# A change to a kernel

A Trainium2 kernel in raw Bass. Each change is traced through the code before it is run; then its result is given, and at the end why.

## The inputs

From the reference program:

~~~python
D_MODEL = 2048
BATCH = 1
SEQ = 256
DEPTH = 1
DIFF_HEADS = 8
DIFF_D = 64
NSA_HEADS = 8
NSA_KV = 2
NSA_GROUP = NSA_HEADS // NSA_KV
NSA_DK = 128
NSA_DV = 128
CMP_LEN = 32
CMP_STRIDE = 16
CMP_HIDDEN = 256
SLC_LEN = 64
SLC_TOPK = 16
WINDOW = 512
N_BUCKETS = 32
MAX_DISTANCE = 128
D_FF = 5632
CONV_W = 3
Q_BLOCK = 128
EPS = 1e-6
NEG = -1e30
FORCE = 1e30
TINY = 1e-30
DIFF_QK = DIFF_HEADS * 2 * DIFF_D
DIFF_V = DIFF_HEADS * 2 * DIFF_D
NSA_Q = NSA_HEADS * NSA_DK
NSA_K = NSA_KV * NSA_DK
NSA_V = NSA_KV * NSA_DV
N_GATES = NSA_HEADS * 3
SPLIT_SIZES = (DIFF_QK, DIFF_QK, DIFF_V, NSA_Q, NSA_K, NSA_V, NSA_K, NSA_V, NSA_K, NSA_V, N_GATES)
IN_COLS = 2 * DIFF_QK + DIFF_V + NSA_Q + 3 * (NSA_K + NSA_V) + N_GATES
MIX_WIDTH = DIFF_HEADS * 2 * DIFF_D + NSA_HEADS * NSA_DV
ATTN_WIDTH = D_MODEL // 2
HEAD_DIM = 64
N_Q_HEADS = ATTN_WIDTH // HEAD_DIM
N_KV_HEADS = 2
GROUP = N_Q_HEADS // N_KV_HEADS
KV_WIDTH = N_KV_HEADS * HEAD_DIM
WINDOW_2 = 128
BLOCK = 128
def setup_inputs(seed=0):
    out = dict(first_inputs(seed))
    for name, value in second_inputs(seed + 1).items():
        if name != "x":
            out[name + "_2"] = value
    return out
def setup_inputs(seed=0):
    import zlib
    import numpy as np
    out = dict(_drawn_inputs(seed))
    spreads = {}
    factors = {'lambda_q2': 8.0,
     'cmp_pos_k': 8.0,
     'conv_b': 5.884,
     'rnn_lb_logits_2': 8.0,
     'rnn_norm_gain_2': 3.908}
    for name, (base, spread) in spreads.items():
        noise = np.random.default_rng([zlib.crc32(name.encode()), seed]).standard_normal(out[name].shape)
        drawn = base * np.exp(spread * noise) if base else spread * noise
        out[name] = __import__('jax').numpy.asarray(drawn.astype(out[name].dtype))
    for name, factor in factors.items():
        out[name] = (out[name] * factor).astype(out[name].dtype)
    return out
~~~

## The kernel

This version passes the check below. Parts that the changes do not touch are left out, as marked.

~~~python
import math
import numpy as np
import concourse.bass as bass
from concourse import mybir
from contextlib import ExitStack
F32 = mybir.dt.float32
F32R = mybir.dt.float32r
ALU = mybir.AluOpType
ACT = mybir.ActivationFunctionType
AX = mybir.AxisListType
P = 128
D = 2048
S = 256
TT = S // P
# ... lines 15 to 24 left out
NC = (S - CMP_LEN) // CMP_STRIDE + 1
# ... lines 26 to 31 left out
HA, HR = 16, 8
C_QA, C_KA, C_VA, C_QR, C_FR, C_IR, C_GR = 0, 1024, 1152, 1280, 2304, 3328, 4352
# ... lines 34 to 69 left out
def shape_constants():
# ... lines 71 to 94 left out
    keep = np.zeros((P, 8, P), np.float32)
    u, t = i[:, None], i[None, :]
    for n, ln in enumerate(LEVELS):
# ... lines 98 to 100 left out
        keep[:, n, :] = same & (u % (2 * ln) < ln) & (t % (2 * ln) >= ln)
    sums[:, 7, :] = u > t
    sums[:, 8, :] = u <= t
    keep[:, 7, :] = u == t
    c["sums"] = sums
    c["keep"] = keep
# ... lines 107 to 109 left out
def build(nc, w, out, scratch):
    G = plan()
    ctx = ExitStack()
    sems = {}
    def ev(name):
        if name not in sems:
            sems[name] = ctx.enter_context(nc.semaphore(name))
        return sems[name]
    with ctx:
        def sb(name, shape, dt=F32, on=ctx):
            return on.enter_context(nc.sbuf_tensor(name, shape, dt))
        stage = sb("stage", [P, STAGES, TILE])
        whi = sb("whi", [P, SPLITS, TILE], F32R)
        wlo = sb("wlo", [P, SPLITS, TILE], F32R)
        x = sb("x", [P, TT, D])
        ident = sb("ident", [P, P])
        grow = sb("grow", [P, D])
        cols = sb("cols", [P, 96])
        posT = sb("posT", [P, 2, CMP_LEN])
        convT = sb("convT", [P, 4, 2 * F1 // P])
        small = sb("small", [P, 24])
        hstat = sb("hstat", [P, 3, 16])
        lbs = sb("lbs", [P, 48])
        half = sb("half", [P, 1])
        parts = sb("parts", [P, TT, 8])
        stat = sb("stat", [P, 2, 16])
        here = ExitStack()
        actT = sb("actT", [P, KC, 2 * S], F32R, here)
        here.close()
        mixer1 = ExitStack()
        QT = sb("QT", [P, 32, S], F32, mixer1)
        proj = sb("proj", [P, TT, IN1], F32, mixer1)
        bias = sb("bias", [P, 16, SK], F32, mixer1)
        work = sb("work", [P, 3072], F32, mixer1)
        gates = sb("gates", [P, TT, GATES], F32, mixer1)
        part = sb("part", [P, 2, HID], F32, mixer1)
        stack = sb("stack", [P, 32], F32, mixer1)
        mixer1.close()
        scores = work[:, 0:4 * SK].rearrange("p (a m k) -> p a m k", a=2, m=2)
        probs = work[:, 4 * SK:6 * SK].rearrange("p (a k) -> p a k", a=2)
        probsT = work[:, 6 * SK:8 * SK].rearrange("p (a k) -> p a k", a=2)
        flat = proj[:, :, :].rearrange("p t n -> p (t n)")
        hankel = grow[:, :].rearrange("p (h j) -> p h j", h=8)
        vecs = flat[:, 8192:8192 + 6 * P].rearrange("p (r j) -> p r j", r=6)
        lamv = work[:, 0:256].rearrange("p (a c) -> p a c", a=4)
        tab = work[0:NB_BUCKETS, 512:528]
        hot = work[0:NB_BUCKETS, 1024:1024 + SK]
        flip = work[:, 1536:1664]
        urow = work[0:16, 2048:2048 + SK]
        blocks = grow[:, :].rearrange("p (v l g c) -> p v l g c", v=2, l=CMP_LEN, g=NKV)
        w2 = proj[:, 0, C_KC:C_KC + 512].rearrange("p (v a n) -> p v a n", v=2, a=2)
        hid = proj[:, 1, C_KC:C_KC + 4 * 32].rearrange("p (v a c) -> p v a c", v=2, a=2)
        kcT = proj[:, 1, C_KC + 128:C_KC + 128 + 32]
        vc = proj[0:NC, 1, C_KC + 192:C_KC + 192 + NKV * P].rearrange("p (g d) -> p g d", g=NKV)
        pcs = proj[:, 0, C_DK:C_DK + HN * TT * NC].rearrange("p (h t c) -> p h t c", h=HN, t=TT)
        keepc = proj[:, 0, C_DK + 256:C_DK + 256 + 2 * TT * NC].rearrange("p (a t c) -> p a t c", a=2, t=TT)
        cst = proj[:, 0, C_DK + 384:C_DK + 384 + 3 * HN * TT].rearrange("p (a h t) -> p a h t", a=3, h=HN)
        pcT = probs[0:NC, :, 0:P]
        mixer2 = ExitStack()
        QT2 = sb("QT2", [P, 32, S], F32, mixer2)
        proj2 = sb("proj2", [P, TT, IN2], F32, mixer2)
        far = sb("far", [P, SK], F32, mixer2)
        scores2 = sb("scores2", [P, 2, SK], F32, mixer2)
        probsT2 = sb("probsT2", [P, 2, SK], F32, mixer2)
        sinks = sb("sinks", [P, 2, HA], F32, mixer2)
        sums = sb("sums", [P, 9, P], F32, mixer2)
        keep = sb("keep", [P, 8, P], F32, mixer2)
# ... lines 177 to 183 stand in the diff
        fac = fackf[:, 0, :, :]
        kf = fackf[:, 1, :, :]
        attm = proj2[:, 0, C_QR:C_QR + 1024].rearrange("p (l t) -> p l t", l=8)
        qf = proj2[:, 1, C_QR:C_QR + 1024].rearrange("p (l t) -> p l t", l=8)
        sig_q = logf[:, :, :, :].rearrange("p t h k -> p (t h k)").rearrange("p (h s) -> p h s", h=HR)
        lnf = fackf[:, :, :, :].rearrange("p a l t -> p (a l t)").rearrange("p (h s) -> p h s", h=HR)
        sig_g = fackf[:, :, :, :].rearrange("p a l t -> p a (l t)")
        ffn = ExitStack()
        sb("actT_place", [P, KC, 2 * S], F32R, ffn)
        yacc = sb("yacc", [P, TT, D], F32, ffn)
        both = ExitStack()
        gT1 = sb("gT1", [P, 24, 2 * S], F32R, both)
        pre = sb("pre", [P, 4, S + 2], F32, both)
        both.close()
        gT2 = sb("gT2", [P, 32, 2 * S], F32R, ffn)
        ffn.close()
        diag = yacc[:, 0, 0:TT * P].rearrange("p (t q) -> p t q", t=TT)
        lowsum = grow[:, 0:4 * S].rearrange("p (a s) -> p a s", a=4)
        post = grow[:, 4 * S:8 * S].rearrange("p (a s) -> p a s", a=4)
        PS = ctx.enter_context(nc.psum_tensor("PS", [P, 8, 512], F32))
        ln = {"dve": 0, "act": 0, "pool": 0}
        def then(eng, name, ins):
            ln[name] += 1
            ins.then_inc(ev("self_" + name), 1)
            eng.wait_ge(ev("self_" + name), ln[name])
        GAIN = {"n1": 0, "n2": 16, "n3": 32, "n4": 48, "attn": 64, "subln": 72, "rnn": 73, "one": 74}
        C_LB = 76
        def gain_of(turn, c):
            if turn == "mix1":
                at = GAIN["subln"] if c < HD else GAIN["one"]
            elif turn == "mix2":
                at = GAIN["attn"] + c if c < 8 else GAIN["rnn"]
            else:
                at = GAIN[turn] + c
            return cols[:, at:at + 1]
        def src_of(turn, t, c):
            if turn == "mix1":
                at = C_DQ + c * P if c < HD else C_NQ + (c - HD) * P
                return proj[:, t, at:at + P]
            if turn == "mix2":
                at = C_QA + c * P if c < 8 else C_IR + (c - 8) * P
                return proj2[:, t, at:at + P]
            return x[:, t, c * P:(c + 1) * P]
        WT = {"in1": (w["w_in"][0], 0), "out1": (w["w_out"][0], 0),
              "down1a": (w["w_down"][0], 0), "down1b": (w["w_down"][0], 24),
              "in2": (w["w_in_2"][0], 0), "out2": (w["w_out_2"][0], 0),
              "down2a": (w["w_down_2"][0], 0), "down2b": (w["w_down_2"][0], 32)}
        UP = {"up1a": (w["w_up"][0], 0, F1, 256), "up1b": (w["w_up"][0], 12 * 256, F1, 256),
              "up2a": (w["w_up_2"][0], 0, 256, 512), "up2b": (w["w_up_2"][0], 8 * 512, 256, 512)}
        PAIRS = {"in1": 5, "out1": 2, "down1a": 2, "down1b": 0, "in2": 5, "out2": 2, "down2a": 2, "down2b": 2}
        WIDTH = {("in1", 11): GATES, ("in2", 10): 256}
        def width(name, b):
            return WIDTH.get((name, b), NW)
        def used(n):
            return n + SPLITS
        def tok_order(eng, name, tile, take, before, defer, extra, ahead):
            g, pairs = G[name], PAIRS[name]
            T = g.tiles
            def one(i, b, base, prev):
                for j in range(T):
                    if not (b == 0 and j < AHEAD and prev is None and before is None):
                        tile(i, b, j, base + j)
                    if j == SPLITS - 1:
                        if prev is not None and take is not None:
                            take(*prev)
                        if prev is None and before is not None:
# ... lines 250 to 329 left out
        def _(pool):
# ... lines 331 to 362 left out
            for v in range(2):
                for g in range(NKV):
                    for a in range(2):
                        src = QT[:, 24 + 2 * v + g, 16 * a:16 * a + 16 * NC].rearrange("p (c b) -> p b c", b=16)
                        add = posT[:, v, 16 * a:16 * a + 16].rearrange("p (b o) -> p b o", o=1).broadcast_to((P, 16, NC))
                        pool.tensor_tensor(blocks[:, v, 16 * a:16 * a + 16, g, 0:NC], src, add, ALU.add).then_inc(ev("blocks_done"), 1)
# ... lines 369 to 383 left out
            pool.dma_start(sinks[:, 0, :], w["attn_sinks_2"][0:1, :].broadcast_to((P, HA))).then_inc(ev("mix2_in"), 16)
            pool.dma_start(sums[:, :, :], w["sums"]).then_inc(ev("mix2_in"), 16)
            pool.dma_start(keep[:, :, :], w["keep"]).then_inc(ev("mix2_in"), 16)
# ... lines 387 to 414 left out
        def _(act):
# ... lines 416 to 574 left out
            for n in range(HD * TT):
                h, t = n // TT, n % TT
                last = nc.scalar.activation(work[:, n * P:(n + 1) * P], proj[:, t, C_DQ + h * P:C_DQ + (h + 1) * P], ACT.Square,
                                            accum_out=hstat[:, 0, n:n + 1])
            last.then_inc(ev("hssq"), 1)
            split_turned("mix1")
            tok("out1", "squares", then_first="up1a")
            squares_of_x(1)
            split_turned("n2")
            last_up = feat("up1a", True)
            last_down = tok("down1a", yacc, before=last_up, defer=True)
            last_up = feat("up1b", True, before=last_down)
            tok("down1b", "squares of sums", before=last_up, then_first="in2")
            squares_of_x(2)
            split_turned("n3")
            tok("in2", proj2)
            for m, n in enumerate(TURN2):
                if m % 2 == 0:
                    act.wait_ge(ev("qt2_mm"), m + 1)
                    nc.scalar.activation(QT2[:, 2 * n:2 * n + 2, :].rearrange("p c s -> p (c s)"), PS[:, m % 8, :], ACT.Copy,
                                         scale=64 ** -0.5 if n < 4 else 1.0).then_inc(ev("qt2_a"), 1)
            act.wait_ge(ev("qt2_a"), 7)
            act.wait_ge(ev("qt2_d"), 6)
            nc.scalar.activation(sig_q, QT2[:, 16:24, :], ACT.Sigmoid).then_inc(ev("sig"), 1)
            nc.scalar.activation(QT2[:, 24:32, :], QT2[:, 24:32, :], ACT.Sigmoid).then_inc(ev("sig"), 1)
            nc.scalar.activation(sig_g, proj2[:, :, C_GR:C_GR + 1024], ACT.Sigmoid).then_inc(ev("sig"), 1)
            act.wait_ge(ev("f_done"), 1)
            nc.scalar.activation(lnf, QT2[:, 24:32, :], ACT.Ln).then_inc(ev("ln_done"), 1)
            for n in range(4):
                act.wait_ge(ev("logf_mm"), n + 1)
                nc.scalar.activation(logf[:, n // 2, 4 * (n % 2):4 * (n % 2) + 4, :].rearrange("p a b -> p (a b)"),
                                     PS[:, n, :], ACT.Copy).then_inc(ev("logf_out"), 1)
            def window_exp(s):
                if s < HA:
                    act.wait_ge(ev("max2"), s + 1)
                    for q, (lo, hi) in enumerate(((0, P), (P, SK))):
                        nc.scalar.activation(scores2[:, s % 2, lo:hi], scores2[:, s % 2, lo:hi], ACT.Exp,
                                             bias=stat[:, s % 2, q:q + 1], accum_out=stat[:, s % 2, 4 + q:5 + q])
                    nc.scalar.activation(stat[:, s % 2, 6:8], stat[:, s % 2, 0:2], ACT.Exp,
                                         bias=sinks[:, 0, s:s + 1]).then_inc(ev("exp2"), 1)
            def window_turned(s):
                if 2 <= s < HA + 2:
                    act.wait_ge(ev("pt_mm2"), s - 1)
                    if s >= 4:
                        act.wait_ge(ev("pv_mm2"), s - 3)
                    nc.scalar.activation(probsT2[:, s % 2, :], PS[:, 7, 0:SK], ACT.Copy).then_inc(ev("pt_out2"), 1)
            def cross_out(h):
                act.wait_ge(ev("cross_mm"), h + 1)
                if h >= 1:
                    act.wait_ge(ev("o_mm"), 2 * h)
                nc.scalar.activation(crossT[:, :], PS[:, 4, 0:P], ACT.Copy).then_inc(ev("cross_out"), 1)
            def o_out(n):
                h, t = n // TT, n % TT
                act.wait_ge(ev("o_mm"), n + 1)
                nc.scalar.activation(proj2[:, t, C_FR + h * P:C_FR + (h + 1) * P], PS[:, 5, 0:P], ACT.Copy)
                nc.scalar.activation(PS[:, 5, P:2 * P], PS[:, 5, 0:P], ACT.Square, accum_out=hstat[:, 0, n:n + 1])\
                    .then_inc(ev("o_out"), 1)
            NR = HR * TT
            def decays(n):
                act.wait_ge(ev("exps_mm"), n + 1)
                if n >= 1:
                    act.wait_ge(ev("qf"), n)
                    act.wait_ge(ev("kf"), n)
                nc.scalar.activation(fac.rearrange("p a b -> p (a b)"), PS[:, 0:2, :].rearrange("p a b -> p (a b)"),
                                     ACT.Exp).then_inc(ev("fac"), 1)
            decays(0)
            for n in range(NR + 3):
                window_turned(n)
                if 1 <= n <= NR and (n - 1) % TT == 1:
                    cross_out((n - 1) // TT)
                if n >= 3:
                    o_out(n - 3)
                if n + 1 < NR:
                    decays(n + 1)
                window_exp(n)
            first_tiles("out2")
            act.wait_ge(ev("o_out2"), HA)
            act.wait_ge(ev("o_out"), NR)
            for t in range(TT):
                last = nc.scalar.activation(squares[t][:, 0:1024], proj2[:, t, C_QA:C_QA + 1024],
                                            ACT.Square, accum_out=small[:, t:t + 1])
            last.then_inc(ev("ssq"), 1)
            split_turned("mix2")
            tok("out2", "squares", then_first="up2a")
            squares_of_x(3)
            split_turned("n4")
            last_up = feat("up2a", False)
            last_down = tok("down2a", yacc, before=last_up, defer=True)
            last_up = feat("up2b", False, before=last_down)
            tok("down2b", "squares of sums", before=last_up)
        @block.vector
        def _(dve):
            def first_tiles(name):
                n = G[name].first
                for j in range(AHEAD):
                    dve.wait_ge(ev("hi_done"), n + j + 1)
                    nc.vector.tensor_tensor(wlo[:, j, :], stage[:, j, :], whi[:, j, :].bitcast(F32), ALU.subtract)\
                        .then_inc(ev("lo_done"), 1)
            def tok(name, add, before=None, extra=None, then_first=None):
                g = G[name]
                def tile(i, b, j, n):
                    s = b * g.tiles + j
                    wd = TC * (width(name, b) if i is None else NW)
                    dve.wait_ge(ev("hi_done"), n + 1)
                    nc.vector.tensor_tensor(wlo[:, s % SPLITS, 0:wd], stage[:, s % STAGES, 0:wd],
                                            whi[:, s % SPLITS, 0:wd].bitcast(F32), ALU.subtract).then_inc(ev("lo_done"), 1)
                def take(i, b):
                    col, nb, bank, wd = place(name, i, b)
                    if add:
                        dve.wait_ge(ev("tile_used"), used((nb + 1) * g.tiles + g.first))
                        for t in range(TT):
                            last = nc.vector.tensor_tensor(yacc[:, t, span(col, wd)], PS[:, 4 * g.turned + 2 * bank + t, 0:wd],
                                                           yacc[:, t, span(col, wd)], ALU.add)
                        last.then_inc(ev("acc_free"), 1)
                    dve.wait_ge(ev("grow_in"), 16 * (NORMED[name] + 1))
                    dve.wait_ge(ev("part"), nb + (4 * NORMED[name] + 1))
                    for t in range(TT):
                        src = yacc[:, t, span(col, wd)] if add else PS[:, 2 * bank + t, 0:wd]
                        last = nc.vector.tensor_tensor(yacc[:, t, span(col, wd)], src, grow[:, span(col, wd)], ALU.mult)
                    if not add:
                        last.then_inc(ev("acc_free"), 1)
                tok_order(dve, name, tile, take if name in NORMED else None, before, False, extra,
                          None if then_first is None else lambda: first_tiles(then_first))
            def feat(name, conv, before=None):
                g = G[name]
                gT = gT1 if conv else gT2
                def tiles(i, js):
                    for j in js:
                        dve.wait_ge(ev("hi_done"), i * FT + (g.first + j + 1))
                        nc.vector.tensor_tensor(wlo[:, j % SPLITS, :], stage[:, j, :], whi[:, j % SPLITS, :].bitcast(F32),
                                                ALU.subtract).then_inc(ev("lo_done"), 1)
                def join(i, s):
                    dve.wait_ge(ev("low_out"), i + (g.acc + 1))
                    to = pre[:, :, 2:2 + S] if conv else lowsum
                    nc.vector.tensor_tensor(to, PS[:, 4 * (s ^ g.turned):4 * (s ^ g.turned) + 4, 0:S], lowsum, ALU.add).then_inc(ev("pre_done"), 1)
                def taps(i):
                    for tap, name_ in ((1, "tap_mid"), (0, "conv_done")):
                        if tap:
                            dve.wait_ge(ev("tap"), i * 4 + 4 * (g.acc + 1))
                        else:
                            dve.wait_ge(ev("tap_mid"), i + (g.acc + 1))
                        for a in range(4):
                            f = i * 2 + (2 * (g.acc if name == "up1b" else 0) + a % 2 + F1 // P * (a // 2))
                            last = nc.vector.scalar_tensor_tensor(post[:, a, :], pre[:, a, tap:tap + S],
                                                                  convT[:, tap, span(f, 1)], post[:, a, :],
                                                                  ALU.mult, ALU.add)
# ... lines 721 to 760 left out
            def mean_square(k, src, dst, count, ready, n):
                dve.wait_ge(ev(ready), n)
                nc.vector.tensor_scalar(dst, src, 1.0 / count, EPS, ALU.mult, ALU.add).then_inc(ev("var"), 1)
            def root_of_x(k, n):
                dve.wait_ge(ev("ssq"), k)
                me(nc.vector.tensor_reduce(small[:, 0:2], parts[:, :, 4:6], AX.X, ALU.add))
                nc.vector.tensor_scalar(small[:, 2:4], small[:, 0:2], 1.0 / D, EPS, ALU.mult, ALU.add).then_inc(ev("var"), 1)
# ... lines 768 to 777 left out
            def residual(name, n):
                dve.wait_ge(ev("part"), 4 * NORMED[name] + 4)
                me(nc.vector.tensor_reduce(small[:, 0:2], parts[:, :, 0:4], AX.X, ALU.add))
                nc.vector.tensor_scalar(small[:, 2:4], small[:, 0:2], 1.0 / D, EPS, ALU.mult, ALU.add).then_inc(ev("var"), 1)
                dve.wait_ge(ev("rstd"), n)
                for k in range(2 * TT):
                    t, half_ = k // 2, slice((k % 2) * 1024, (k % 2 + 1) * 1024)
                    nc.vector.scalar_tensor_tensor(x[:, t, half_], yacc[:, t, half_], small[:, 4 + t:5 + t], x[:, t, half_],
                                                   ALU.mult, ALU.add).then_inc(ev("resid"), 1)
            def me(ins):
                then(dve, "dve", ins)
# ... lines 789 to 798 left out
            me(nc.vector.tensor_copy(cols[:, 0:74], PS[:, 7, 0:74]))
            me(nc.vector.tensor_scalar(cols[:, 72:73], cols[:, 72:73], 1.0 - LAM_INIT, None, ALU.mult))
            me(nc.vector.memset(cols[:, 74:75], 1.0))
            me(nc.vector.tensor_copy(cols[:, C_LB:C_LB + 16], PS[:, 7, 74:90]))
# ... lines 803 to 805 left out
            me(nc.vector.tensor_tensor(lamv[:, 0:2, :], lamv[:, 0:2, :], lamv[:, 2:4, :], ALU.mult))
            me(nc.vector.tensor_tensor(lbs[:, 32:40], cols[:, C_LB:C_LB + 8], cols[:, C_LB + 8:C_LB + 16], ALU.max))
            nc.vector.tensor_tensor(lbs[:, 0:8], cols[:, C_LB:C_LB + 8], lbs[:, 32:40], ALU.subtract)
            nc.vector.tensor_tensor(lbs[:, 8:16], cols[:, C_LB + 8:C_LB + 16], lbs[:, 32:40], ALU.subtract)
            nc.vector.tensor_reduce(small[:, 8:10], lamv[:, 0:2, :], AX.X, ALU.add).then_inc(ev("lam_dot"), 1)
# ... lines 811 to 815 left out
            me(nc.vector.tensor_tensor(small[:, 12:13], small[:, 11:12], small[:, 10:11], ALU.subtract))
            me(nc.vector.tensor_scalar(small[:, 12:13], small[:, 12:13], LAM_INIT, None, ALU.subtract))
            me(nc.vector.tensor_tensor(lbs[:, 32:40], lbs[:, 16:24], lbs[:, 24:32], ALU.add))
            me(nc.vector.reciprocal(lbs[:, 32:40], lbs[:, 32:40]))
            me(nc.vector.tensor_tensor(lbs[:, 32:40], lbs[:, 16:24], lbs[:, 32:40], ALU.mult))
            me(nc.vector.tensor_scalar(lbs[:, 40:48], lbs[:, 32:40], -1.0, 1.0, ALU.mult, ALU.add))
# ... lines 822 to 840 left out
            def masked(src, k, op):
# ... lines 842 to 844 left out
                me(last)
# ... lines 846 to 850 left out
            def compressed_scores(s):
                if s == 9:
# ... lines 853 to 855 left out
                    masked(pcs, 1, ALU.add)
                    me(nc.vector.tensor_reduce(flat_h[:, 0, :], flat_p, AX.X, ALU.max))
                    nc.vector.tensor_tensor(flat_p, flat_p, wide(0), ALU.subtract).then_inc(ev("cmp_shift"), 1)
            def compressed_probs(s):
                if s == 10:
# ... lines 861 to 863 left out
                    me(nc.vector.tensor_reduce(flat_h[:, 1, :], flat_p, AX.X, ALU.add))
                    me(nc.vector.tensor_scalar(flat_h[:, 1, :], flat_h[:, 1, :], TINY, None, ALU.max))
                    me(nc.vector.reciprocal(flat_h[:, 1, :], flat_h[:, 1, :]))
                    gate0 = gates[:, :, :].rearrange("p t (h b) -> p h t b", b=3)[:, :, :, 0]
                    me(nc.vector.tensor_tensor(cst[:, 2, :, :], cst[:, 1, :, :], gate0, ALU.mult))
                    nc.vector.tensor_tensor(flat_p, flat_p, wide(2), ALU.mult).then_inc(ev("cmp_probs"), 1)
            def front(s):
# ... lines 871 to 876 left out
                me(nc.vector.tensor_tensor(scores[:, s % 2, 0:maps, :], PS[:, 2 * (s % 2):2 * (s % 2) + maps, 0:SK], b, ALU.add))
                nm = stat[:, s % 2, 0:4].rearrange("p (m q) -> p m q", q=2)
                nc.vector.tensor_reduce(nm[:, 0:maps, 0], scores[:, s % 2, 0:maps, 0:P], AX.X, ALU.max, negate=True)
                nc.vector.tensor_reduce(nm[:, 0:maps, 1], scores[:, s % 2, 0:maps, P:SK], AX.X, ALU.max, negate=True)\
                    .then_inc(ev("max1"), 1)
            def weigh(s):
# ... lines 883 to 885 left out
                me(nc.vector.reciprocal(st[:, 8:8 + k], st[:, 4:4 + k]))
                if s < HD:
                    me(nc.vector.tensor_scalar(st[:, 10:12], st[:, 10:12], small[:, 12:13], None, ALU.mult))
# ... lines 889 to 893 left out
                    me(last)
                    for q, (lo, hi) in enumerate(((0, P), (P, SK))):
                        last = nc.vector.scalar_tensor_tensor(probs[:, s % 2, lo:hi], scores[:, s % 2, 1, lo:hi],
                                                              st[:, 10 + q:11 + q], probs[:, s % 2, lo:hi],
                                                              ALU.mult, ALU.add)
# ... lines 899 to 903 left out
            def take_out(s):
# ... lines 905 to 916 left out
                else:
                    nc.vector.tensor_tensor(at[1], o[:, 2, :], at[1], ALU.add).then_inc(ev("self_dve"), 1)
                    nc.vector.scalar_tensor_tensor(at[0], o[:, 0, :], wt[:, 0:1], at[0], ALU.mult, ALU.add)
                dve.wait_ge(ev("self_dve"), ln["dve"])
                nc.vector.scalar_tensor_tensor(at[mine], o[:, mine, :], wt[:, mine:mine + 1], at[mine], ALU.mult, ALU.add)\
# ... lines 922 to 944 left out
            me(nc.vector.memset(pre[:, :, 0:2], 0.0))
            root_of_x(2, 4)
            split_turned("n2")
            last_up = feat("up1a", True)
            tok("down1a", False, before=last_up)
            last_up = feat("up1b", True, before=nothing)
            dve.wait_ge(ev("acc_free"), 2 + G["down1b"].acc)
            tok("down1b", True, before=last_up, then_first="in2")
            residual("down1b", 5)
            root_of_x(3, 6)
            split_turned("n3")
            tok("in2", False)
            dve.wait_ge(ev("acc_free"), 2 + G["in2"].acc + G["in2"].blocks)
            for v in range(NKV):
                src = proj2[:, :, C_KA + v * 64:C_KA + (v + 1) * 64]
                for u in range(2):
                    last = nc.vector.tensor_copy(kdup[:, :, v, u, :], src)
            last.then_inc(ev("kdup"), 1)
            for m, n in enumerate(TURN2):
                if m % 2:
                    dve.wait_ge(ev("qt2_mm"), m + 1)
                    nc.vector.tensor_scalar(QT2[:, 2 * n:2 * n + 2, :].rearrange("p c s -> p (c s)"), PS[:, m % 8, :],
                                            64 ** -0.5 if n < 4 else 1.0, None, ALU.mult).then_inc(ev("qt2_d"), 1)
            dve.wait_ge(ev("sig"), 1)
            me(nc.vector.tensor_tensor(QT2[:, 16:24, :], QT2[:, 16:24, :], sig_q, ALU.mult))
            dve.wait_ge(ev("sig"), 2)
            for h in range(HR):
                f = QT2[:, 24 + h, :]
                nc.vector.tensor_scalar(f, f, lbs[:, 40 + h:41 + h], lbs[:, 32 + h:33 + h], ALU.mult, ALU.add)
            dve.wait_ge(ev("sig"), 3)
            gr = proj2[:, :, C_GR:C_GR + 1024]
            nc.vector.tensor_tensor(gr, gr, sig_g, ALU.mult).then_inc(ev("f_done"), 1)
            dve.wait_ge(ev("ln_done"), 1)
            nc.vector.tensor_scalar(QT2[:, 24:32, :], QT2[:, 24:32, :], -1.0, 1.0, ALU.mult, ALU.add).then_inc(ev("key_done"), 1)
            dve.wait_ge(ev("mix2_in"), 64)
            me(nc.vector.tensor_scalar(sinks[:, 1, :], sinks[:, 0, :], -1.0, None, ALU.mult))
            def front2(s):
                dve.wait_ge(ev("log_mm2"), s + 1)
                if s >= 2:
                    dve.wait_ge(ev("pt_mm2"), s - 1)
                slope = -(2.0 ** (-8.0 * (s + 1) / HA))
                me(nc.vector.scalar_tensor_tensor(scores2[:, s % 2, :], far[:, :], slope, PS[:, 6, 0:SK], ALU.mult, ALU.add))
                st = stat[:, s % 2, :]
                nc.vector.tensor_reduce(st[:, 0:1], scores2[:, s % 2, 0:P], AX.X, ALU.max, negate=True)
                me(nc.vector.tensor_reduce(st[:, 1:2], scores2[:, s % 2, P:SK], AX.X, ALU.max, negate=True))
                nc.vector.tensor_scalar(st[:, 0:2], st[:, 0:2], sinks[:, 1, s:s + 1], None, ALU.min).then_inc(ev("max2"), 1)
            def weigh2(s):
                dve.wait_ge(ev("exp2"), s + 1)
                st = stat[:, s % 2, :]
                me(nc.vector.tensor_tensor(st[:, 4:6], st[:, 4:6], st[:, 6:8], ALU.add))
                me(nc.vector.reciprocal(wsum[:, s % 4, :], st[:, 4:6]))
            def take_out2(s):
                dve.wait_ge(ev("pv_mm2"), s + 1)
                for t in range(TT):
                    last = nc.vector.tensor_scalar(proj2[:, t, C_QA + s * 64:C_QA + (s + 1) * 64],
                                                   PS[:, 7, SK + t * 64:SK + (t + 1) * 64], wsum[:, s % 4, t:t + 1], None, ALU.mult)
                last.then_inc(ev("o_out2"), 1)
            wsum = lbs[:, 0:8].rearrange("p (s t) -> p s t", s=4)
            NR = HR * TT
            for n in range(NR + 2):
                if n < NR:
                    h, t = n // TT, n % TT
                    dve.wait_ge(ev("fac"), n + 1)
                    if n >= 1:
                        dve.wait_ge(ev("att_mm"), n)
                    q = QT2[:, 16 + h, t * P:(t + 1) * P].rearrange("p (o t) -> p o t", o=1).broadcast_to((P, 8, P))
# ... lines 1011 to 1020 stand in the diff
                    weigh2(n - 1)
                if n >= 2:
                    take_out2(n - 2)
            first_tiles("out2")
            mean_square(0, small[:, 0:2], small[:, 2:4], 1024, "ssq", 4)
            dve.wait_ge(ev("o_out"), NR)
            mean_square(0, hstat[:, 0, :], hstat[:, 1, :], P, "o_out", NR)
            dve.wait_ge(ev("rstd"), 7)
            for t in range(TT):
                o = proj2[:, t, C_QA:C_QA + 1024]
                nc.vector.tensor_scalar(o, o, small[:, 4 + t:5 + t], None, ALU.mult).then_inc(ev("mixed2"), 1)
            dve.wait_ge(ev("rstd"), 8)
            r = hstat[:, 2, :].rearrange("p (h t o) -> p h t o", t=TT, o=1)
            for t in range(TT):
                g = proj2[:, t, C_GR:C_GR + 1024].rearrange("p (h d) -> p h d", h=HR)
                me(nc.vector.tensor_tensor(g, g, r[:, :, t, :].broadcast_to((P, HR, P)), ALU.mult))
                nc.vector.tensor_tensor(proj2[:, t, C_IR:C_IR + 1024], proj2[:, t, C_FR:C_FR + 1024],
                                        proj2[:, t, C_GR:C_GR + 1024], ALU.mult).then_inc(ev("mixed2"), 1)
            split_turned("mix2")
            tok("out2", False, then_first="up2a")
            residual("out2", 9)
            root_of_x(5, 10)
            split_turned("n4")
            last_up = feat("up2a", False)
            tok("down2a", False, before=last_up)
            last_up = feat("up2b", False, before=nothing)
            dve.wait_ge(ev("acc_free"), 2 + G["down2b"].acc)
            tok("down2b", True, before=last_up)
            residual("down2b", 11)
        @block.tensor
        def _(pe):
            def tok(name, lhs, up=None, turned=None, extra=None):
                g, pairs = G[name], PAIRS[name]
                T = g.tiles
                def one(i, b, base):
                    _, nb, bank, wd = place(name, i, b)
                    pe.wait_ge(ev("acc_free"), nb + (g.acc + 1))
                    for j in range(T):
                        if turned is not None and b == 0:
                            pe.wait_ge(ev("actlo_" + turned), max(4, TC * (j + 1)))
                        if up is not None and b == 0 and j == T - (2 if up.startswith("up2") else 1):
                            pe.wait_ge(ev("g_lo"), 1 + G[up].acc + G[up].blocks)
                        s = (b * T + j) % SPLITS
                        pe.wait_ge(ev("lo_done"), base + (j + 1 + STAGES))
                        for c in range(TC):
                            k = TC * j + c
                            h, l = whi[:, s, c * wd:(c + 1) * wd], wlo[:, s, c * wd:(c + 1) * wd]
                            for t in range(TT):
                                o = PS[:, 4 * g.turned + 2 * bank + t, 0:wd]
                                ah, al = lhs[:, k, t * P:(t + 1) * P], lhs[:, k, S + t * P:S + (t + 1) * P]
                                nc.tensor.matmul(o, ah, h, start=k == 0, stop=False)
                                nc.tensor.matmul(o, ah, l, start=False, stop=False)
                                last = nc.tensor.matmul(o, al, h, start=False, stop=k == TC * T - 1)
                        last.then_inc(ev("tile_used"), 1)
                if up is not None:
                    pe.wait_ge(ev("pre_done"), 1 + G[up].acc + G[up].blocks)
                    pe.wait_ge(ev("g_lo"), G[up].acc + G[up].blocks)
                if pairs:
                    with pe.Fori(0, pairs) as i:
                        for b in range(2):
                            one(i, b, i * (2 * T) + (g.first + b * T))
                for b in range(2 * pairs, g.blocks):
                    if extra is not None:
                        extra(b)
                    one(None, b, g.first + b * T)
            def feat(name, down=None, turned=None):
# ... lines 1087 to 1254 left out
            for m, n in enumerate(TURN2):
                if m >= 8:
                    pe.wait_ge(ev("qt2_d" if m % 2 else "qt2_a"), (m - 8) // 2 + 1)
                for c in range(2):
                    for t in range(TT):
                        if n == 4:
                            src = kdup[:, t, c, :, :].rearrange("p u d -> p (u d)")
                        else:
                            at = C_QA + (2 * n + c) * P if n < 4 else C_QR + (2 * n + c - 16) * P
                            src = proj2[:, t, at:at + P]
                        last = nc.tensor.transpose(PS[:, m % 8, c * S + t * P:c * S + (t + 1) * P], src, ident[:, :])
                last.then_inc(ev("qt2_mm"), 1)
            pe.wait_ge(ev("qt2_a"), 7)
            pe.wait_ge(ev("qt2_d"), 6)
            pe.wait_ge(ev("ln_done"), 1)
            pe.wait_ge(ev("f_done"), 1)
            for n in range(4):
                for k in range(4):
                    h, t = 4 * (n % 2) + k, n // 2
                    last = nc.tensor.transpose(PS[:, n, k * P:(k + 1) * P], lnf[:, h, t * P:(t + 1) * P], ident[:, :])
                last.then_inc(ev("logf_mm"), 1)
            pe.wait_ge(ev("logf_out"), 4)
            def window_scores(s):
                if s >= 1:
                    pe.wait_ge(ev("max2"), s)
                rows = slice(64 * (s % 2), 64 * (s % 2) + 64)
                q, k = QT2[rows, s // 2, :], QT2[rows, 8 + s // (HA // NKV), :]
                nc.tensor.matmul(PS[:, 6, 0:P], q[:, 0:P], k[:, 0:P], start=True, stop=True)
                nc.tensor.matmul(PS[:, 6, P:SK], q[:, P:S], k[:, 0:S], start=True, stop=True).then_inc(ev("log_mm2"), 1)
            def window_turn(r):
                pe.wait_ge(ev("exp2"), r + 1)
                if r >= 1:
                    pe.wait_ge(ev("o_out2"), r)
                for b in range(3):
                    last = nc.tensor.transpose(PS[:, 7, b * P:(b + 1) * P], scores2[:, r % 2, b * P:(b + 1) * P], ident[:, :])
                last.then_inc(ev("pt_mm2"), 1)
            def window_values(r):
                pe.wait_ge(ev("pt_out2"), r + 1)
                v = C_VA + r // (HA // NKV) * 64
                pt, o = probsT2[:, r % 2, :], PS[:, 7, SK:SK + P]
                nc.tensor.matmul(o[:, 0:64], pt[:, 0:P], proj2[:, 0, v:v + 64], start=True, stop=True)
                nc.tensor.matmul(o[:, 64:P], pt[:, P:2 * P], proj2[:, 0, v:v + 64], start=True, stop=False)
                nc.tensor.matmul(o[:, 64:P], pt[:, 2 * P:3 * P], proj2[:, 1, v:v + 64], start=False, stop=True)\
                    .then_inc(ev("pv_mm2"), 1)
            NR = HR * TT
            pe.wait_ge(ev("key_done"), 1)
            pe.wait_ge(ev("mix2_in"), 64)
            def exponents(n):
                h, t = n // TT, n % TT
                if n >= 1:
                    pe.wait_ge(ev("fac"), n)
                lf = logf[:, t, h, :]
                nc.tensor.matmul(PS[:, 0, :], lf, sums[:, 0:4, :].rearrange("p l t -> p (l t)"), start=True, stop=True)
                nc.tensor.matmul(PS[:, 1, 0:3 * P], lf, sums[:, 4:7, :].rearrange("p l t -> p (l t)"), start=True, stop=True)
                nc.tensor.matmul(PS[:, 1, 3 * P:4 * P], lf, sums[:, 7 + t, :], start=True, stop=True).then_inc(ev("exps_mm"), 1)
            exponents(0)
            for n in range(NR + 3):
                if 1 <= n <= NR:
                    r = n - 1
                    h, t = r // TT, r % TT
                    pe.wait_ge(ev("qf"), r + 1)
                    pe.wait_ge(ev("kf"), r + 1)
                    if r >= 1:
                        pe.wait_ge(ev("att_out"), r)
                    if t == 1:
                        pe.wait_ge(ev("kcross_done"), h + 1)
                        if h >= 1:
                            pe.wait_ge(ev("cross_out"), h)
                        nc.tensor.matmul(PS[:, 4, 0:P], kcross[:, :], qf[:, 7, :], start=True, stop=True).then_inc(ev("cross_mm"), 1)
                    for l in range(8):
                        lhs = kf[:, l, :] if l < 7 else QT2[:, 24 + h, t * P:(t + 1) * P]
# ... lines 1326 to 1346 stand in the diff
                    exponents(n + 1)
                if 2 <= n < HA + 2:
                    window_values(n - 2)
            pe.wait_ge(ev("o_out"), NR)
            pe.wait_ge(ev("ssq"), 4)
            turn("mix2", "mixed2", 4)
            tok("out2", actT, turned="mix2")
            pe.wait_ge(ev("acc_free"), 2 + G["out2"].acc + G["out2"].blocks)
            turn("n4", "diag", 8)
            feat("up2a", turned="n4")
            tok("down2a", gT2, "up2a")
            feat("up2b", "down2a")
            tok("down2b", gT2, "up2b")
_INS = ["x", "pre_mix_norm", "w_in", "lambda_q1", "lambda_k1", "lambda_q2", "lambda_k2", "diff_subln", "cmp_pos_k",
        "cmp_pos_v", "cmp_k_w1", "cmp_k_w2", "cmp_v_w1", "cmp_v_w2", "rel_bias", "w_out", "post_mix_norm",
        "pre_ffn_norm", "w_up", "conv_w", "conv_b", "w_down", "post_ffn_norm", "w_in_2", "attn_sinks_2",
        "attn_out_gain_2", "rnn_lb_logits_2", "rnn_norm_gain_2", "w_out_2", "mix_pre_gain_2", "mix_post_gain_2",
        "mlp_pre_gain_2", "mlp_post_gain_2", "w_up_2", "w_down_2"]
def kernel(**inputs):
    import concourse.bacc as bacc
    from concourse.bass_utils import run_bass_kernel_spmd
    nc = bacc.Bacc("TRN2", target_bir_lowering=False, num_devices=1)
    arrays, w = {}, {}
    for name in _INS:
        a = np.ascontiguousarray(inputs[name])
        arrays[f"in_{name}"] = a
        w[name] = nc.dram_tensor(f"in_{name}", a.shape, F32, kind="ExternalInput").ap()
    for name, a in shape_constants().items():
        arrays[f"const_{name}"] = a
        w[name] = nc.dram_tensor(f"const_{name}", a.shape, F32, kind="ExternalInput").ap()
    out = nc.dram_tensor("out", (1, S, D), F32, kind="ExternalOutput").ap()
    scratch = nc.dram_tensor("bias_by_distance", (16, SK), F32, kind="Internal").ap()
    build(nc, w, out, scratch)
    r = run_bass_kernel_spmd(nc, [arrays], core_ids=[0])
    return r.results[0]["out"]
~~~

## The check

Each version is built for the chip and then run in the instruction-level simulator with its race detector on. The run must end, and the outputs must be finite and agree with the reference within bounds. A version can fail by a data race, a semaphore race, a deadlock, NaN or inf, wrong values, a read of memory that it has not written, or a refusal by the build. The simulator fills memory that was never written with NaN and refuses most reads of bytes that still belong to an earlier tile.

## Change 1, to the kernel above

~~~diff
--- before.py
+++ after.py
@@ -177,7 +177,6 @@
         logf = sb("logf", [P, TT, HR, P], F32, mixer2)
         fackf = sb("fackf", [P, 2, 8, P], F32, mixer2)
         kcross = sb("kcross", [P, P], F32, mixer2)
-        attT = sb("attT", [P, 2, P], F32, mixer2)
         crossT = sb("crossT", [P, P], F32, mixer2)
         mixer2.close()
         kdup = QT2[:, 10:12, :].rearrange("p t (v u d) -> p t v u d", v=NKV, u=2)
@@ -1011,10 +1010,10 @@
                     nc.vector.tensor_tensor(qf, fac, q, ALU.mult).then_inc(ev("qf"), 1)
                 if 1 <= n <= NR:
                     dve.wait_ge(ev("att_mm"), n)
-                    me(nc.vector.tensor_tensor(attm, PS[:, 2:4, :].rearrange("p a (l t) -> p (a l) t", t=P), keep[:, :, :], ALU.mult))
-                    if n >= 3:
-                        dve.wait_ge(ev("o_mm"), n - 2)
-                    nc.vector.tensor_reduce(attT[:, (n - 1) % 2, :], attm.rearrange("p l t -> p t l"), AX.X, ALU.add).then_inc(ev("att_out"), 1)
+                    if n >= 2:
+                        dve.wait_ge(ev("o_mm"), n - 1)
+                    nc.vector.tensor_tensor(attm, PS[:, 2:4, :].rearrange("p a (l t) -> p (a l) t", t=P), keep[:, :, :], ALU.mult)\
+                        .then_inc(ev("att_out"), 1)
                 if n < HA:
                     front2(n)
                 if 1 <= n <= HA:
@@ -1326,21 +1325,21 @@
                         rhs = qf[:, l, :] if l < 7 else QT2[:, 16 + h, t * P:(t + 1) * P]
                         last = nc.tensor.matmul(PS[:, 2 + l // 4, (l % 4) * P:(l % 4 + 1) * P], lhs, rhs, start=True, stop=True)
                     last.then_inc(ev("att_mm"), 1)
-                if n < HA:
-                    window_scores(n)
-                if n >= 3:
-                    r = n - 3
+                if 2 <= n < NR + 2:
+                    r = n - 2
                     h, t = r // TT, r % TT
                     pe.wait_ge(ev("att_out"), r + 1)
                     if r >= 1:
                         pe.wait_ge(ev("o_out"), r)
                     v = C_IR + h * P
-                    if t == 0:
-                        nc.tensor.matmul(PS[:, 5, 0:P], attT[:, r % 2, :], proj2[:, 0, v:v + P], start=True, stop=True).then_inc(ev("o_mm"), 1)
-                    else:
-                        nc.tensor.matmul(PS[:, 5, 0:P], attT[:, r % 2, :], proj2[:, 1, v:v + P], start=True, stop=False)
+                    for l in range(8):
+                        last = nc.tensor.matmul(PS[:, 5, 0:P], attm[:, l, :], proj2[:, t, v:v + P], start=l == 0, stop=t == 0 and l == 7)
+                    if t == 1:
                         pe.wait_ge(ev("cross_out"), h + 1)
-                        nc.tensor.matmul(PS[:, 5, 0:P], crossT[:, :], proj2[:, 0, v:v + P], start=False, stop=True).then_inc(ev("o_mm"), 1)
+                        last = nc.tensor.matmul(PS[:, 5, 0:P], crossT[:, :], proj2[:, 0, v:v + P], start=False, stop=True)
+                    last.then_inc(ev("o_mm"), 1)
+                if n < HA:
+                    window_scores(n)
                 if 2 <= n < HA + 2:
                     window_turn(n - 2)
                 if n + 1 < NR:
~~~

### Trace

1. The hunks, in order.
   - Hunk 1 removes the SBUF tile `attT` ([P, 2, P], F32). No new tile appears, so space only shrinks.
   - Hunk 2 (DVE loop) drops the reduction over `l`. The masked product into `attm` (in `proj2[:, 0, C_QR...]`) now carries `att_out`, and the wait before it is `o_mm` at n - 1 from n >= 2. It reads PS banks 2 and 3.
   - Hunk 3 (PE loop) moves the output product from r = n - 3 to r = n - 2. It uses eight accumulating matmuls over `attm[:, l, :]` into PS bank 5, plus the cross term when t == 1. It also moves `window_scores(n)` after this block.

2. Operands and arithmetic. The old code summed `attm` over `l` and multiplied `attT` by `proj2[:, t, v:v + P]`. The new one multiplies each `attm[:, l, :]` by the same rows and accumulates, with `start=l == 0`. By linearity the sum is the same. For t == 0 the last of the eight has stop; for t == 1 the cross matmul, `start=False, stop=True`, closes the group. Each operand is [128, 128] F32 in SBUF and the output is 128 columns of bank 5, which is legal. The values come from `C_IR` (3328 on), while `attm` occupies columns 1280 to 2303, so they do not overlap. No value fault here.

3. Is `attm` overwritten while PE still reads it? At DVE trip n, the product for r = n - 1 is written after `dve.wait_ge(ev("o_mm"), n - 1)`. The count n - 1 means the output groups for r = 0..n-2 have finished, since `last.then_inc(ev("o_mm"), 1)` sits on the final matmul of each group. The Trainium skill's TensorE page states that matmuls complete in program order, so the other matmuls of the group are covered too. At n = 2 the wait is 1, at n = 16 it is 15. The overwrite is ordered.

4. Does PE read `attm` before it is written? For r = n - 2 PE waits `att_out` at r + 1, now attached to the multiply itself. At n = 2 that is 1, from DVE trip 1. This closes. Banks 2 and 3 are rewritten by the next attention group after `pe.wait_ge(ev("att_out"), r)`, which still follows the DVE read of them.

5. Bank 5: PE's write for r waits `o_out` at r, meaning ACT has finished `o_out(r - 1)`, including its square into `PS[:, 5, P:2 * P]`. So a collision is excluded. The question is whether that wait can always be met now that the product is one trip earlier. ACT's loop is unchanged:
   - trip n starts with `window_turned(n)`, which for 2 <= n < 18 waits `pt_mm2` at n - 1;
   - next is `cross_out` on even n;
   - then `o_out(n - 3)` for n >= 3, followed by `decays(n + 1)` and `window_exp(n)`.
   
   Hence `o_out` reaches n - 2 only in ACT trip n, after the `pt_mm2` wait of that trip.

6. PE trips by hand.
   - Trip 0: `window_scores(0)` gives `log_mm2` 1; `exponents(1)` waits `fac` 1, and then `exps_mm` is 2.
   - Trip 1: attention r = 0 gives `att_mm` 1; `window_scores(1)` waits `max2` 1, which DVE trip 0 supplies; `exponents(2)` follows.
   - Trip 2: attention r = 1 waits `qf` 2 and `att_out` 1, both from DVE trip 1, giving `att_mm` 2. Output r = 0 needs `att_out` 1 and no `o_out`; `o_mm` becomes 1. `window_scores(2)` needs `max2` 2. `window_turn(0)` needs `exp2` 1 and raises `pt_mm2` to 1. `exponents(3)` and `window_values(0)` follow, the latter on `pt_out2` 1 from ACT trip 2, whose own wait is `pt_mm2` 1.
   
   Nothing in the printed waits stops these trips.

7. PE trip 3. Attention r = 2 needs `qf` 3 and `att_out` 2. DVE trip 2 supplies both: it needs `att_mm` 2 and `o_mm` 1, which are there. Then the output block runs with r = 1: `att_out` 2 is met, and `pe.wait_ge(ev("o_out"), 1)` is reached. `window_turn(1)`, the step that would raise `pt_mm2` to 2, comes after this block in the same trip.

8. ACT at that point. Trip 2 passes: `window_turned(2)` on `pt_mm2` 1, `cross_out(0)` on `cross_mm` 1, `decays(3)` on `exps_mm` 4, and `window_exp(2)` on `max2` 3. Trip 3 begins with `window_turned(3)`, whose first line is `act.wait_ge(ev("pt_mm2"), 2)`. Only `window_turn` increments `pt_mm2`, and only `window_turn(0)` has run, so its value is 1. `o_out(0)`, the only source of `o_out` 1, stands behind that wait on the same engine.

9. Can anything break the circle? PE waits for `o_out` 1, ACT's trip 3 holds it behind `pt_mm2` 2, and PE holds that behind its own wait. DVE trip 3 writes `qf` and then stops at `o_mm` 2, which PE trip 3 would give. The Pool queue's factor work, not printed here, shows no part in either semaphore: `pt_mm2` and `o_out` have their increments in the printed PE and ACT loops. The Trainium skill's PSUM page gives ACT's queue as strict FIFO, so `o_out(0)` cannot pass the earlier wait.

10. Was the old order free of this? There, trip n had r = n - 3 and waited `o_out` n - 3, which ACT delivered in trip n - 1, after `pt_mm2` n - 2 from PE's preceding trip. Trip 4 waited for 1 and ACT trip 3 needed `pt_mm2` 2 from PE trip 3. The move to n - 2 removes exactly that trip of slack.

11. The remaining places: `crossT` for h = 0 is waited by `cross_out` 1, which ACT gives in trip 2; the later overwrite waits `o_mm` 2h, after the t == 1 group. No race shows. The circle in steps 7 to 9 does not depend on timing and arises on every schedule, before any output is stored. The forecast is a hang in the third trip of the second mixer's loop.

Verdict before the run: it deadlocks (chance of passing: 3 in 100).

### Result

The version deadlocked.

~~~text
DeadlockException: Deadlock detected!
simulate(): machine quiescent with 45 timeline(s) still parked — deadlock:
  core 0 I-11842: parked on SemWait { wait: SyncWait { sync_type: semaphore, id: 194, ant_name: Some("o_out"), wait_mode: sem_ge_imm, wait_value: Some(1), wait_reg: None }, receive_overhead_ns: 29 }
  core 0 I-14504: parked on SemWait { wait: SyncWait { sync_type: semaphore, id: 100, ant_name: Some("lo_done"), wait_mode: sem_ge_reg, wait_value: None, wait_reg: Some("SP_tmp_1043") }, receive_overhead_ns: 0 }
  core 0 I-1879: parked on SemWait { wait: SyncWait { sync_type: semaphore, id: 134, ant_name: Some("fac"), wait_mode: sem_ge_imm, wait_value: Some(5), wait_reg: None }, receive_overhead_ns: 8 }
[cut]
~~~

## Trying a fix

Steps 7 to 9 found it. I-11842, parked on `o_out` at 1, fits PE's wait for r = 1. ACT's `o_out(0)` stands behind `window_turned(3)`, whose `pt_mm2` 2 is later on PE. The message's other waits, `fac` 5 included, look like followers; it is cut. ACT must drain bank 5 first.

~~~diff
--- before.py
+++ after.py
@@ -639,9 +639,9 @@
             decays(0)
             for n in range(NR + 3):
+                if n >= 3:
+                    o_out(n - 3)
                 window_turned(n)
                 if 1 <= n <= NR and (n - 1) % TT == 1:
                     cross_out((n - 1) // TT)
-                if n >= 3:
-                    o_out(n - 3)
                 if n + 1 < NR:
                     decays(n + 1)
~~~

In ACT trip n, `o_out(n - 3)` now waits only for `o_mm` n - 2, which PE gives in trip n - 1. So PE's trip n wait for `o_out` n - 2 needs nothing from later in that trip. `window_turned(n)` still gets `pt_mm2` n - 1 afterwards, and cross terms keep their order. All counts and tiles stay. The remaining risk is a wait in the left-out Pool loop or a race that the deadlock hid; neither looks likely. Chance of passing: 88 in 100.

The patched version passed the check.

The run confirms that ACT's new order ends the deadlock and shows no race or wrong value; the patched version was not run on a chip. The patch cures the cycle and keeps the whole change. It gives up a little freedom: `window_turned(n)` now stands behind both activations of `o_out(n - 3)`. By the printed waits, issuing `window_turn(n - 2)` before PE's output block would break the circle too; that order was not run.

## Why change 1 failed

The rule comes from the code's waits, with the Trainium skill's PSUM page stating ACT's queue as strict FIFO: an increment cannot overtake an earlier wait on its own engine, so that earlier wait must not need anything that the engine waiting for the increment issues only after its own wait. Before the change the output block ran one trip later, when the count it needed stood behind a turn that PE had already issued. A chip following these waits would hang too (not run).

The trace in hindsight. The cause was the right one; steps 7 to 9 decided it.

One slip, in step 11: "a hang in the third trip". The trip is n = 3 counted from 0, so it is the fourth.

Step 9 rested partly on Pool lines left out; the deadlock bears out that Pool does not break the circle. The patched version keeps the eight matmuls over `attm`, and its pass settles for the check the questions of steps 2 to 5 on accumulation and reuse.

To carry over. When a change moves a pipelined stage on one engine against the others, recheck which trip of the other engine supplies each count the stage waits for, and that no wait standing before that increment needs something the first engine issues only after the stage's wait.
